# A change to a kernel

A Trainium2 kernel in Tile. Each change is traced through the code before it is run; then its result is given, and at the end why.

## The inputs

From the reference program:

~~~python
D_MODEL = 2048
BATCH = 1
SEQ = 512
DEPTH = 2
DEC_BATCH = 1
DEC_SEQ = 64
PAST_LEN = 512
CHUNK = 64
N_AB = (DEPTH + 1) // 2
N_C = DEPTH // 2
D_A = D_MODEL // 2
G_A = 4
C_A = D_A // G_A
MLP_CHUNK = 128
D_B = D_MODEL // 2
HEAD_B = 64
H_B = D_B // HEAD_B
R_W = 64
R_A = 64
D_B_SHIFT = 3 * D_B + R_W + R_A
HEAD_C = 128
H_C = D_MODEL // (2 * HEAD_C)
D_C = H_C * 2 * HEAD_C
Q_BLOCK = 128
P_AB = 3 * D_A + D_B_SHIFT + D_B
P_C = 4 * D_C
DEEPNORM_ALPHA = (2 * DEPTH) ** 0.25
DEEPNORM_BETA = (8 * DEPTH) ** -0.25
LN_EPS = 1e-5
GN_EPS_B = 64e-5
SUBLN_EPS = 1e-5
kernel_name = "hybrid_streaming_gmlp_rwkv7_diffattn_step"
_first_inputs = setup_inputs
~~~

The reference program's inputs, by name, type and shape:

~~~text
x_prompt: float32 [1, 512, 2048]
x_sample: float32 [1, 64, 2048]
state_b_shift: float32 [1, 1, 3200]
state_b_wkv: float32 [1, 1, 16, 64, 64]
cache_c_k: float32 [1, 1, 512, 8, 2, 128]
cache_c_v: float32 [1, 1, 512, 8, 256]
ab_w_in: float32 [1, 2048, 7296]
ab_a_ln_g: float32 [1, 1024]
ab_a_ln_b: float32 [1, 1024]
ab_a_ws: float32 [1, 4, 128, 128]
ab_a_bs: float32 [1, 4, 128]
ab_b_mu: float32 [1, 3200]
ab_b_w0: float32 [1, 1024]
ab_b_w2: float32 [1, 64, 1024]
ab_b_a0: float32 [1, 1024]
ab_b_a2: float32 [1, 64, 1024]
ab_b_kk: float32 [1, 1024]
ab_b_ka: float32 [1, 1024]
ab_b_rk: float32 [1, 16, 64]
ab_b_lnx_g: float32 [1, 1024]
ab_b_lnx_b: float32 [1, 1024]
ab_w_out: float32 [1, 2048, 2048]
ab_ln_g: float32 [1, 2048]
ab_ln_b: float32 [1, 2048]
c_w_in: float32 [1, 2048, 8192]
c_lam_q1: float32 [1, 128]
c_lam_k1: float32 [1, 128]
c_lam_q2: float32 [1, 128]
c_lam_k2: float32 [1, 128]
c_subln_g: float32 [1, 256]
c_w_out: float32 [1, 2048, 2048]
c_ln_g: float32 [1, 2048]
c_ln_b: float32 [1, 2048]
~~~

## The kernel

This version passes the check below. Parts that the changes do not touch are left out, as marked.

~~~python
import math
from contextlib import ExitStack
import numpy as np
import concourse.bass as bass
import concourse.tile as tile
from concourse import mybir
from concourse._compat import with_exitstack
F32 = mybir.dt.float32
F32R = mybir.dt.float32r
AF = mybir.ActivationFunctionType
ALU = mybir.AluOpType
AX = mybir.AxisListType
# ... lines 13 to 46 left out
class Engines:
    def __init__(self):
        self.pe = 0.0
        self.free, self.made, self.left, self.ring = {}, {}, {}, {}
# ... lines 51 to 53 left out
    def cost(self, i, eng, outs, ins):
        n = max([math.prod(c for _, c in ap[1:]) for _, ap, _ in outs + ins] or [0])
        op = i.opcode
        if eng == "PE":
# ... lines 58 to 69 left out
        if eng == "Activation":
            ns = 190 + 0.85 * n
            if op == "Activation":
                f = str(i.func).split(".")[-1]
# ... lines 74 to 77 left out
        if eng == "Pool":
# ... lines 79 to 86 left out
    def record(self, i):
        eng = str(i.engine).split(".")[-1]
        acc = lambda l: [(o.bass_ap.tensor, o.ap, o.dtype) for o in l if hasattr(o, "bass_ap")]
        outs, ins = acc(i.outs), acc(i.ins)
        if not outs:
            return
        at = self.pe if eng == "PE" else self.free.get(eng, 0.0)
        for x, _, _ in ins:
            at = max(at, self.made.get(x.name, 0.0) + 40)
        for x, _, _ in outs:
            if x.name not in self.made:
                tag = getattr(x, "tag", None)
                if tag is not None:
                    r = self.ring.setdefault(tag, [])
                    r.append(x.name)
                    b = (getattr(x, "bufs", None) or x.tag_meta.bufs) if x.tag_meta else 1
                    if len(r) > b:
                        at = max(at, self.made.get(r[-b - 1], 0.0), self.left.get(r[-b - 1], 0.0))
        if i.opcode == "DMACopy":
            self.free[eng] = at + 500
            end = at + 500 + (5000 if min(ap[-1][1] for _, ap, _ in outs + ins) <= 64 else 2600)
        elif eng == "PE":
            self.pe = at + self.cost(i, eng, outs, ins)
            end = self.pe + 260
        else:
            ns = self.cost(i, eng, outs, ins)
            if eng in self.port and not any(x.space == PSUM for x, _, _ in outs + ins):
                for a, b in sorted(self.port["Pool" if eng == "DVE" else "DVE"]):
                    if a <= at < b:
                        at = b
                self.port[eng] = self.port[eng][-7:] + [(at, at + ns)]
            end = self.free[eng] = at + ns
            end += 30
        for x, _, _ in ins:
            self.left[x.name] = max(self.left.get(x.name, 0.0), end)
        for x, _, _ in outs:
            self.made[x.name] = max(self.made.get(x.name, 0.0), end)
class Flow:
    def __init__(self):
        self.t = 0.0
        self.sides = []
# ... lines 128 to 136 stand in the diff
                at.append(e.free.get("Activation", 0.0) - act)
            return max(at + [e.pe]) - e.pe
        return left
    def once(self, cond):
        return lambda: 0.0 if cond() else math.inf
    def add(self, gen, after=0.0):
        h = [self.t + after, gen, None]
        self.sides.append(h)
        return h
    def later(self, ns, emit):
        def gen():
            if callable(ns):
                yield ns
            emit()
            yield 0, 0
        self.add(gen(), 0 if callable(ns) else ns)
    def step(self, h):
        try:
            r = next(h[1])
            h[2] = r if callable(r) else None
            pe_ns, lat = (0, 0) if callable(r) else r
            self.t += pe_ns
            h[0] = self.t + lat
        except StopIteration:
            self.sides.remove(h)
    def tick(self, ns):
        self.t += ns
        for h in list(self.sides):
            if h in self.sides and h[0] <= self.t and (h[2] is None or h[2]() <= 0):
                self.step(h)
    def until(self, cond):
        while not cond():
            h = min(self.sides, key=lambda s: max(s[0], self.t + (s[2]() if s[2] else 0)))
            late = h[2]() if h[2] else 0.0
            assert late < math.inf
            self.t = max(self.t, h[0])
            self.step(h)
    def drain(self, *hs):
        self.until(lambda: not any(h in self.sides for h in hs) if hs else not self.sides)
# ... lines 176 to 180 left out
def hybrid_step(ctx: ExitStack, tc: tile.TileContext, a: dict, o: list):
# ... lines 182 to 184 left out
    F = Flow()
    nc.push_inst_callback(F.eng.record)
# ... lines 187 to 207 left out
    def xtile(part, src_pool=None, name="x"):
        w = TP[part][1] - TP[part][0]
        return (src_pool or xpool).tile([128, 2, w], F32R, tag=f"x{part}", name=f"{name}{part}")
    def copy(eng, out, in_):
        (eng.copy if eng is act else eng.tensor_copy)(out, in_)
    def affine(eng, out, in_, scale, bias=None):
        if eng is act:
            act.activation(out=out, in_=in_, func=AF.Identity, scale=scale, **({} if bias is None else {"bias": bias}))
        else:
            eng.tensor_scalar(out=out, in0=in_, scalar1=scale, scalar2=bias, op0=ALU.mult,
                              **({} if bias is None else {"op1": ALU.add}))
    def split(x, src, hi, lo):
        copy(hi, x[:, 0, :], src)
        lo.tensor_tensor(out=x[:, 1, :], in0=src, in1=x[:, 0, :].bitcast(F32), op=ALU.subtract)
    def to_tokens(src, part, c0=0):
# ... lines 223 to 232 left out
    def to_features(src, part, f0, m0=0):
# ... lines 234 to 249 left out
                k = 4 * U.qorder[i % 4]
                sp.dma_start(out=r, in_=Wv[:, k:k + 4, U.n0:U.n0 + 128])
            else:
                k = 4 * U.qorder[2 * U.half + i % 4 // 2] + 2 * (i % 2)
                sp.dma_start(out=wide(r), in_=Wv[:, k:k + 2, U.n0:U.n0 + 256])
            wstate["raw"][i] = r
            wstate["dma"] += 1
    def w_conv(upto):
        while wstate["conv"] <= upto and wstate["conv"] < 4 * len(units):
            i = wstate["conv"]
            w_dma(i)
            r = wstate["raw"].pop(i)
            wh = wsp.tile([128, 4, 128], F32R, name="wh")
            wl = wsp.tile([128, 4, 128], F32R, name="wl")
            act.copy(wh, r)
            eng = pool if (i % 4) in units[i // 4].pool_lo else dve
            eng.tensor_tensor(out=wl, in0=r, in1=wh.bitcast(F32), op=ALU.subtract)
            wstate["ws"][i] = (wh, wl)
            wstate["ws"].pop(i - 4, None)
            wstate["conv"] += 1
            w_dma(i + RAW - 1)
    done = [0]
    prog = set()
    hq = []
    def run_half(u, U):
        if U.half == 0:
            hq[:] = [pp.tile([128, 512], F32, tag="p", name="p")[:, 0:256], ps("p1")[:, 0:256]]
        for c in range(4):
            i = 4 * u + c
            if c % 2 == 0:
                w_conv(i + 1)
            wh, wl = (wide(w) for w in wstate["ws"][i])
            for kk in range(2):
                x = U.x(0, 4 * U.qorder[2 * U.half + c // 2] + 2 * (c % 2) + kk)
                first, last = U.half + c + kk == 0, U.half and c == 3 and kk == 1
                for t in range(2):
                    ts = slice(128 * t, 128 * t + 128)
                    pe.matmul(hq[t], x[:, 0, ts], wh[:, kk, :], start=first, stop=False)
                    F.tick(256 / 2.35)
                    pe.matmul(hq[t], x[:, 1, ts], wh[:, kk, :], start=False, stop=False)
# ... lines 290 to 296 stand in the diff
    def run_unit():
        u = done[0]
        U = units[u]
        if U.half is not None:
            run_half(u, U)
            done[0] += 1
            return
        pt = {}
        for hp in range(2):
            i = 4 * u + 2 * hp
            ahead = {(0, 0): i + 2, (0, 4): i + 3}
            if i:
                w_conv(i + 1)
            else:
                w_conv(0)
                ahead = {(0, 1): 1, (1, 0): 2, (1, 4): 3}
            for pi, part in enumerate(U.parts):
                c0, c1 = TP[part]
                if part not in pt:
                    pt[part] = pp.tile([128, 512], F32, tag="p", name="p")
                out = pt[part][:, 0:c1 - c0]
                for kk in range(8):
                    wh, wl = wstate["ws"][i + kk // 4]
                    x = U.x(part, 4 * U.qorder[2 * hp + kk // 4] + kk % 4)
                    pe.matmul(out, wh[:, kk % 4, :], x[:, 0, :], start=(hp == 0 and kk == 0), stop=False)
                    F.tick((c1 - c0) / 2.35)
                    pe.matmul(out, wh[:, kk % 4, :], x[:, 1, :], start=False, stop=False)
                    F.tick((c1 - c0) / 2.35)
                    pe.matmul(out, wl[:, kk % 4, :], x[:, 0, :], start=False, stop=(hp == 1 and kk == 7))
                    if (pi, kk) in ahead:
                        w_conv(ahead[pi, kk])
                    prog.add((u, part, 4 * U.qorder[2 * hp + kk // 4] + kk % 4))
                    F.tick((c1 - c0) / 2.35)
                if hp == 1:
                    U.evac(part, out)
        done[0] += 1
    l0 = ctx.enter_context(ExitStack())
    lp = l0.enter_context(tc.tile_pool(name="lp", bufs=1))
    ap_ = l0.enter_context(tc.tile_pool(name="ap", bufs=2))
# ... lines 336 to 347 left out
    xseq = [(part, 8 * hf + k) for hf in range(2) for part in range(2) for k in range(8)]
    def x_prep():
        for part, k in xseq:
            q = to_features(XT[part, k // 4], part, 128 * (k % 4), MP[part][0])
            x = xtile(part)
            split(x, q, act, dve)
# ... lines 354 to 379 left out
    def got(d):
        def get(part, k):
            F.until(lambda: (part, k) in d)
            return d[part, k]
        return get
# ... lines 385 to 401 left out
    for hd in range(8):
# ... lines 403 to 410 left out
    for part in range(2):
# ... lines 412 to 414 left out
    with tc.tile_pool(name="xld", bufs=4) as xlp:
        for hf in range(2):
            for part in range(2):
                for g in (2 * hf, 2 * hf + 1):
# ... lines 419 to 453 left out
        def ev_va(j, part, p):
            if part == 0:
                vft[j] = ap_.tile([128, T], F32, tag="af", bufs=4, name="vf")
                vtt[j] = ap_.tile([128, 5, 128], F32, tag="at", name="vt")
            act.copy(vft[j][:, TP[part][0]:TP[part][1]], p)
            F.add(va_post(j, part))
        def gated(j):
            vt = ap_.tile([128, 5, 128], F32, tag="at", name="vn")
# ... lines 462 to 672 left out
    def prepare(g):
        w2 = LOADS[g][0]
        yield F.once(lambda: 24 in ready)
        yield F.need(w2, TW, act=600)
# ... lines 677 to 691 left out
        for ms, ch in (((0, 1), (0, 4)), ((2, 3, 4), (4, 9))):
# ... lines 693 to 698 left out
            act.activation(out=EP[:, ch[0]:ch[1], :], in_=qv, func=AF.Exp, scale=-DEC)
            act.activation(out=EN[:, ch[0]:ch[1], :], in_=qv[:, :, 1:65], func=AF.Exp, scale=DEC)
        yield F.once(lambda: 8 + g in ready)
        k = HT[8 + g]
        yield F.need(k, act=600)
        sq = fp.tile([128, T], F32, tag="f", name="sq")
        act.activation(out=sq, in_=k, func=AF.Square, scale=KKV[:, g:g + 1])
        yield F.need(sq, dve=1000)
        sqs = hi_lo(sq)
        yield F.need(dve=1000)
# ... lines 709 to 711 left out
        yield F.need(sqs[1], dve=800, act=1500)
# ... lines 713 to 718 left out
        yield F.need(dve=1000)
# ... lines 720 to 723 left out
        yield F.once(lambda: g in ready)
        r = HT[g]
        yield F.need(km, r, dve=1000)
        rkm = fp.tile([128, T], F32, tag="f", name="rkm")
        dve.scalar_tensor_tensor(out=rkm, in0=r, scalar=RKV[:, g:g + 1], in1=km, op0=ALU.mult, op1=ALU.mult)
        yield F.need(dve=1000)
        PRE[g] = (EP, EN, kk, nb, km, rkm)
    def rwkv(g):
# ... lines 732 to 740 left out
        yield F.need(dve=2000)
# ... lines 742 to 744 left out
        yield F.need(dve=2000)
# ... lines 746 to 777 left out
        yield F.need(dve=2000)
# ... lines 779 to 787 left out
        yield F.need(st, dve=1500)
# ... lines 789 to 796 left out
        yield F.need(rkms[1], dve=1500)
# ... lines 798 to 803 left out
        for t in range(1, 16):
# ... lines 805 to 807 left out
            dve.tensor_reduce(out=XX[:, t, 0:t], in_=pr[:, 0:t, 0:t], axis=AX.X, op=ALU.add)
# ... lines 809 to 819 left out
        yield F.need(X16, early=-2000)
# ... lines 821 to 823 left out
        yield F.need(PT, V16, dve=2000)
# ... lines 825 to 843 left out
        for cs in ((8, 0), (1,), (2,), (3,), (4,), (5,), (6,), (7,)):
# ... lines 845 to 852 left out
            yield F.need(ZB, *R1.values(), dve=2000)
# ... lines 854 to 889 left out
    def normalise(g, yq, yq8, bon):
# ... lines 891 to 896 left out
        dve.tensor_reduce(out=mn[:, 0:8], in_=yv, axis=AX.X, op=ALU.add)
        dve.tensor_reduce(out=mn[:, 8:9], in_=y8, axis=AX.X, op=ALU.add)
# ... lines 899 to 902 left out
        yield F.need(y2, dve=400)
        dve.tensor_reduce(out=va_, in_=y2, axis=AX.X, op=ALU.add)
        act.activation(out=va_, in_=va_, func=AF.Sqrt, scale=1.0 / 64, bias=EPS[:, 1:2])
        yield F.need(va_, dve=400)
        dve.reciprocal(out=va_, in_=va_)
        dve.tensor_tensor(out=yd, in0=yd, in1=va_.to_broadcast([128, 9, 64]), op=ALU.mult)
        yield F.need(yd, dve=800)
# ... lines 910 to 923 left out
        yield F.need(dve=400)
# ... lines 925 to 937 left out
    def branch_b():
        for g in range(8):
# ... lines 940 to 942 left out
            yield F.once(lambda: g in PRE and 16 + g in ready)
            yield from rwkv(g)
    def reload(src, dst, part, order, pool_, last, ahead, pace):
# ... lines 946 to 956 left out
        for i, k in enumerate(order):
            yield F.once(lambda: (last, part, i) in prog and (i < 15 or part or a_done))
            yield F.need(ts[i] if i in ts else GT[7], dve=1000, act=1500)
            x = xtile(part)
            split(x, (ts.pop(i) if i in ts else GT[7])[:, 0:c1 - c0], act, dve)
            dst[part, k] = x
            yield F.need(x, early=pace)
            load(i + ahead)
    hb = F.add(branch_b())
    while done[0] < n_l0 - 1:
        run_unit()
    F.drain(hb)
    F.until(lambda: free["g"] >= 7)
    kord = [4 * q + i for q in order0 for i in range(4)]
    hr = F.add(reload(Y0, YK, 0, kord, fp, n_l0 - 1, 8, 0))
    q = ps()
    for s in range(2):
        pe.transpose(q[:25, 128 * s:128 * s + 128], HL[:, s, :], ident)
    hl = fp.tile([25, 2, 128], F32, tag="t5", bufs=1, name="hl")
    dve.tensor_copy(hl, q[:25, 0:256].rearrange("p (s f) -> p s f", s=2))
    sp.dma_start(out=o[2][0, 0].rearrange("(n p) -> n p", p=128), in_=hl[:, 0, :])
    sp.dma_start(out=o[4][0, 0].rearrange("(n p) -> n p", p=128), in_=hl[:, 1, :])
    run_unit()
    X1 = [dram.tile([128, T], F32, name=f"x1_{k}") for k in range(16)]
    def norm_stats(z, zst, zmv, part, n):
        for i, m in enumerate(MP[part]):
            r = rows(m)
            dve.bn_stats(out=zst[:r, i, n // 4, :], in_=z[:r, i, 128 * n - 384:128 * n + 128])
        if n == 15:
            for i, m in enumerate(MP[part]):
                r = rows(m)
                dve.bn_aggr(out=zmv[:r, i, :], in_=zst[:r, i, :, :].rearrange("p a b -> p (a b)"))
            act.activation(out=zmv[:, :, 1:2], in_=zmv[:, :, 1:2], func=AF.Sqrt, bias=EPS[:, 0:1])
            dve.reciprocal(out=zmv[:, :, 1:2], in_=zmv[:, :, 1:2])
    zt, zst, zmv = {}, {}, {}
    def z_tiles(zp, part, n=4):
        nm = len(MP[part])
        zt[part] = zp.tile([128, nm, 2048], F32, name=f"z{part}")
        zst[part] = zp.tile([128, nm, n, 6], F32, name=f"zst{part}")
        zmv[part] = zp.tile([128, nm, 2], F32, name=f"zmv{part}")
        pool.memset(zmv[part], 1.0)
        if part and n == 4:
            pool.memset(zt[part][64:128, 2, :], 0.0)
    P = {}
    XR = {}
    def post0t(n, p):
        z = zt[0]
        cs = slice(256 * n, 256 * n + 256)
# ... lines 1005 to 1010 stand in the diff
            yield from normed0(0)
    def post0(n, ot, xr):
        yield F.need(ot, xr, dve=1500)
        q0, q1 = to_tokens(ot, 1)
        z = zt[1]
        dve.scalar_tensor_tensor(out=z[:, 0:2, 128 * n:128 * n + 128], in0=xr[:, 0:2, :], scalar=ALPHA, in1=q0,
                                 op0=ALU.mult, op1=ALU.add)
        dve.scalar_tensor_tensor(out=z[:64, 2, 128 * n:128 * n + 128], in0=xr[:64, 2, :], scalar=ALPHA, in1=q1,
                                 op0=ALU.mult, op1=ALU.add)
        if n % 4 == 3:
            yield F.need(dve=1500)
            norm_stats(z, zst[1], zmv[1], 1, n)
        if n == 15:
            yield from normed0(1)
# ... lines 1025 to 1046 stand in the diff
        xr = P["w2"].tile([128, 3, 128], F32, tag="xr1", name="xr")
        cs = slice(128 * n, 128 * n + 128)
        sp.dma_start(out=xr[:, 0:2, :], in_=xp_ap[256:512, cs].rearrange("(t p) d -> p t d", p=128))
        sp.dma_start(out=xr[:64, 2, :], in_=xs_ap[:, cs])
        XR[1, n] = xr
    def z_load(n):
        cs = slice(256 * n, 256 * n + 256)
        sp.dma_start(out=zt[0][:, :, cs], in_=xp_ap[0:256, cs].rearrange("(t p) d -> p t d", p=128))
    def ev_out0t(n, p):
        if n == 0:
            F.drain(hr)
            l0.close()
            P["le"] = ctx.enter_context(ExitStack())
            P["x1"] = P["le"].enter_context(tc.tile_pool(name="x1p", bufs=16))
            P["e1"] = P["le"].enter_context(tc.tile_pool(name="e1", bufs=1))
            P["zx"] = ctx.enter_context(ExitStack())
            P["zp"] = P["zx"].enter_context(tc.tile_pool(name="zp0", bufs=1))
            P["w2"] = P["zx"].enter_context(tc.tile_pool(name="w20", bufs=2))
            z_tiles(P["zp"], 0)
            z_load(0)
            z_load(1)
            F.add(reload(Y0, YK, 1, kord, P["w2"], n_l0 - 1, 2, 0))
        if n < 6:
            z_load(n + 2)
        if n == 7:
            z_tiles(P["zp"], 1)
            xr_load(0)
        F.add(post0t(n, p))
    def ev_out0(n, p):
        if n < 15:
            xr_load(n + 1)
        ot = P["w2"].tile([128, 320], F32, tag="rt", name="ot")
        act.copy(ot, p)
        F.add(post0(n, ot, XR.pop((1, n))))
    def xtile1():
        return P["x1"].tile([128, 2, 256], F32R, tag="x0", name="x1_0")
    Y1 = [dram.tile([128, T], F32, name=f"y1_{k}") for k in range(16)]
# ... lines 1084 to 1090 stand in the diff
        else:
            eng.tensor_scalar(out=out, in0=p, scalar1=QSCALE, scalar2=None, op0=ALU.mult)
    def ev_q(hd, j, part, p):
# ... lines 1094 to 1103 stand in the diff
        scaled(act, hi, px)
        dve.scalar_tensor_tensor(out=lo, in0=px, scalar=QSCALE, in1=hi.bitcast(F32), op0=ALU.mult, op1=ALU.subtract)
        scaled(dve, QT[hd, j][:, c0:c0 + pf.shape[1]], pf)
    def ev_k(hd, j, part, p):
        c0, c1 = TP[part]
        if part == 0:
            F.until(lambda: l1done["core"] >= hd - 1)
            KT[hd, j] = P["e1"].tile([128, T], F32, tag=f"kT{j}", name="kT")
        act.copy(KT[hd, j][:, c0:c1], p)
        hi, lo = (x[:, c0:c0 + 256] for x in KX[j])
        act.copy(hi, p[:, 0:256])
        pool.tensor_tensor(out=lo, in0=KT[hd, j][:, c0:c0 + 256], in1=hi.bitcast(F32), op=ALU.subtract)
        if part:
            F.add(k_post(hd, j))
    def k_post(hd, j):
        yield F.need(KT[hd, j], dve=1000)
        kt = P["a1"].tile([128, 5, 128], F32, name="kt", bufs=2)
        for part, (q0, q1) in enumerate([to_tokens(KT[hd, j], part, TP[part][0]) for part in range(2)]):
            m0 = MP[part][0]
            dve.tensor_copy(kt[:, m0:m0 + 2, :], q0)
            if part:
                act.copy(kt[:64, 4, :], q1)
        yield F.need(kt)
        sp.dma_start(out=o[7][0, 0, :, hd, j, :].rearrange("(m p) d -> p m d", p=128), in_=kt[:, 0:4, :])
        sp.dma_start(out=o[9][0, 0, :, hd, j, :], in_=kt[:64, 4, :])
    def ev_v(hd, e, part, p):
        c0, c1 = TP[part]
        if part == 0:
            VTt[hd, e] = P["e1"].tile([128, T], F32, tag="vT", bufs=2, name="vT")
        act.copy(VTt[hd, e][:, c0:c1], p)
        if part:
            F.until(lambda: l1done["core"] >= hd - 1)
            if e == 0:
                VT[hd] = P["a1"].tile([128, 5, 2, 256], F32R, name="V")
                pool.memset(VT[hd][64:128, 4, :, :].bitcast(F32), 0.0)
            F.add(v_post(hd, e))
    def v_post(hd, e):
        yield F.need(VTt[hd, e], dve=800)
        V = VT[hd]
        es = slice(128 * e, 128 * e + 128)
        vt = P["a1"].tile([128, 5, 128], F32, tag="kt", bufs=2, name="vt")
        for part, (q0, q1) in enumerate([to_tokens(VTt[hd, e], part, TP[part][0]) for part in range(2)]):
# ... lines 1146 to 1159 left out
    def ev_g(hd, e, part, p):
        c0, c1 = TP[part]
        if part == 0:
            F.until(lambda: l1done["fin"] >= hd - 2)
# ... lines 1164 to 1167 left out
    def lam_setup():
# ... lines 1169 to 1177 left out
        dve.tensor_reduce(out=le, in_=lr[:, 4:6, :], axis=AX.X, op=ALU.add)
# ... lines 1179 to 1186 left out
    def cached_v(hd):
        src = a["cache_c_v"][0, 0, :, hd, :].rearrange("(m p) e -> p m e", p=128)
        for hf in range(2):
            ms = slice(2 * hf, 2 * hf + 2)
# ... lines 1191 to 1193 left out
            for i in range(2):
                x = VC[2 * hf + i]
                dve.tensor_copy(x[:, 0, :], vr[:, i, :])
            yield F.need(x)
            for i in range(2):
                x = VC[2 * hf + i]
# ... lines 1200 to 1205 left out
    def core(hd):
# ... lines 1207 to 1226 left out
        yield from cached_v(hd)
        yield F.once(lambda: not (hd not in vready))
# ... lines 1229 to 1233 left out
        def scores(i):
            nk = 128 * (i + 1)
            yield F.need(*qT, *kT, *QX[hd % 2][0], *QX[hd % 2][1], *KX[0], *KX[1], dve=1000, act=1000)
            Pt = a2.tile([128, 2, 512], F32, tag="P", name="P")
            mx = a2.tile([128, 2], F32, name="mx")
            sm = a2.tile([128, 2], F32, name="sm")
            qs = [ps("sc"), ps("sc")]
            for j, q in enumerate(qs):
                if i == 0:
                    pe.matmul(q[:, 0:nk], qT[j][:, 0:128], kT[j][:, 0:nk], start=True, stop=True)
                else:
                    qh, ql = (x[:, 128 * i - 128:128 * i] for x in QX[hd % 2][j])
                    three(q[:, 0:nk], qh, ql, [x[:, 0:nk] for x in KX[j]], True, True)
            for j, q in enumerate(qs):
                dve.memset(q[0:64, nk - 64:nk], -1e30)
                dve.tensor_reduce(out=mx[:, j:j + 1], in_=q[:, 0:nk], axis=AX.X, op=ALU.max, negate=True)
                act.activation(out=Pt[:, j, 0:nk], in_=q[:, 0:nk], func=AF.Exp, bias=mx[:, j:j + 1],
                               accum_out=sm[:, j:j + 1])
            yield F.need(Pt, sm, dve=1000)
            rs = a2.tile([128, 2], F32, name="rs", bufs=3)
            dve.reciprocal(out=rs, in_=sm)
            dve.scalar_tensor_tensor(out=rs[:, 1:2], in0=rs[:, 1:2], scalar=NL, in1=sm[:, 0:1], op0=ALU.mult,
                                     op1=ALU.mult)
            dve.scalar_tensor_tensor(out=Pt[:, 0, 0:nk], in0=Pt[:, 1, 0:nk], scalar=rs[:, 1:2], in1=Pt[:, 0, 0:nk],
                                     op0=ALU.mult, op1=ALU.add)
            st[i] = (Pt, rs)
        def values(i):
            nk = 128 * (i + 1)
            at, rs = st.pop(i)
            yield F.need(at, dve=1000)
            q = ps("aT")
            for m in range(i + 1):
                pe.transpose(q[:, 128 * m:128 * m + 128], at[:, 0, 128 * m:128 * m + 128], ident)
            aT = a1.tile([128, 2, 512], F32R, name="aT")
            act.copy(aT[:, 0, 0:nk], q[:, 0:nk])
            dve.tensor_tensor(out=aT[:, 1, 0:nk], in0=q[:, 0:nk], in1=aT[:, 0, 0:nk].bitcast(F32), op=ALU.subtract)
            yield F.need(aT, V, dve=1000)
            q = ps("ov")
            for m in range(i + 1):
                three(q[:, 0:256], aT[:, 0, 128 * m:128 * m + 128], aT[:, 1, 128 * m:128 * m + 128],
                      (V[:, m, 0, :], V[:, m, 1, :]), m == 0, m == i)
            act.activation(out=O[:, i, :], in_=q[:, 0:256], func=AF.Square, scale=rs[:, 0:1], accum_out=ss[:, i:i + 1])
            affine(dve, O[:, i, :], q[:, 0:256], rs[:, 0:1])
        def sample_scores():
            yield F.need(kcT, *qT, *kT, dve=1000)
            q0, q1 = ps("s0"), ps("s1")
            for j in range(2):
                pj = slice(64 * j, 64 * j + 64)
                pe.matmul(q0[pj, :], qT[j][:, 128:192], kcT[:, j, :], start=True, stop=True)
                pe.matmul(q1[pj, 0:64], qT[j][:, 128:192], kT[j][:, 512:576], start=True, stop=True)
            Pt = a2.tile([128, T + 64], F32, tag="P", name="Ps")
            pool.memset(Pt[:, T:], 0.0)
            mx = a2.tile([128, 2], F32, name="mx")
            sm = a2.tile([128, 2], F32, name="sm")
            dve.tensor_reduce(out=mx[:, 0:1], in_=q0, axis=AX.X, op=ALU.max, negate=True)
            dve.tensor_reduce(out=mx[:, 1:2], in_=q1[:, 0:64], axis=AX.X, op=ALU.max, negate=True)
            dve.tensor_tensor(out=mx[:, 0:1], in0=mx[:, 0:1], in1=mx[:, 1:2], op=ALU.min)
            act.activation(out=Pt[:, 0:512], in_=q0, func=AF.Exp, bias=mx[:, 0:1], accum_out=sm[:, 0:1])
            act.activation(out=Pt[:, 512:576], in_=q1[:, 0:64], func=AF.Exp, bias=mx[:, 0:1], accum_out=sm[:, 1:2])
            dve.tensor_tensor(out=sm[:, 0:1], in0=sm[:, 0:1], in1=sm[:, 1:2], op=ALU.add)
            dve.reciprocal(out=sm[:, 0:1], in_=sm[:, 0:1])
            dve.tensor_tensor(out=sm[64:128, 0:1], in0=sm[64:128, 0:1], in1=NL[64:128], op=ALU.mult)
            rr = a1.tile([128, 64], F32, name="rr")
            dve.tensor_scalar(out=rr, in0=IC, scalar1=sm[:, 0:1], scalar2=None, op0=ALU.mult)
            st["s"] = (Pt, rr)
        def sample_values():
            Pt, rr = st.pop("s")
            yield F.need(Pt, rr, dve=1000)
            q = ps("aTs")
            for m in range(5):
                pe.matmul(q[:, 64 * m:64 * m + 64], Pt[:, 128 * m:128 * m + 128], rr, start=True, stop=True)
            aT = a1.tile([128, 2, 512], F32R, tag="aT", name="aTs")
            cs = slice(0, 320)
            dve.tensor_copy(aT[:, 0, cs], q[:, cs])
            dve.tensor_tensor(out=aT[:, 1, cs], in0=q[:, cs], in1=aT[:, 0, cs].bitcast(F32), op=ALU.subtract)
            yield F.need(aT, V, *VC, dve=1000)
            q = ps("ovs")
            for m in range(5):
                cs = slice(64 * m, 64 * m + 64)
                v = VC[m] if m < 4 else V[:, 4]
                three(q[:64, 0:256], aT[:, 0, cs], aT[:, 1, cs], (v[:, 0, :], v[:, 1, :]), m == 0, m == 4)
            act.activation(out=O[:64, 4, :], in_=q[:64, 0:256], func=AF.Square, accum_out=ss[:64, 4:5])
            dve.tensor_copy(O[:64, 4, :], q[:64, 0:256])
# ... lines 1317 to 1328 stand in the diff
    def final(hd):
        yield F.once(lambda: not (hd not in sgready or (hd > 5 and l1done["cache"] < 7)))
        O, ss = OT.pop(hd)
        yield F.need(ss, O, dve=800)
        act.activation(out=ss, in_=ss, func=AF.Sqrt, scale=1.0 / 256, bias=EPS[:, 0:1])
        dve.reciprocal(out=ss, in_=ss)
        for m in range(5):
            n = rows(m)
            dve.tensor_scalar(out=O[:n, m, :], in0=O[:n, m, :], scalar1=ss[:n, m:m + 1], scalar2=1.0 - LAM_INIT,
                              op0=ALU.mult, op1=ALU.mult)
        for part in range(2):
            c0, c1 = TP[part]
            for e in range(2):
                k = 2 * hd + e
                yield F.need(O, SG[hd, e], dve=1000)
                qf = to_features(O, part, 128 * e)
                y = P["a2"].tile([128, c1 - c0], F32, tag=f"y{part}", name="y")
                dve.scalar_tensor_tensor(out=y, in0=qf, scalar=SUBG[:, e:e + 1], in1=SG[hd, e][:, c0:c1],
                                         op0=ALU.mult, op1=ALU.mult)
                direct = part == 0 and hd > 5
                if direct:
                    x = xtile(0)
                    split(x, y, dve, dve)
                    ZK[0, k] = x
                else:
                    F.later(F.need(y), lambda k=k, y=y, c0=c0, c1=c1: sp.dma_start(out=Y1[k][:, c0:c1], in_=y))
        l1done["fin"] = hd
    def attention():
        yield from lam_setup()
        for hd in range(8):
            yield from core(hd)
            if hd < 6:
                yield from final(hd)
            else:
                hf = F.add(final(hd))
        yield F.once(lambda: not (hf in F.sides))
    E.update(out0=ev_out0, out0t=ev_out0t, q=ev_q, k=ev_k, v=ev_v, g=ev_g)
    while done[0] < n_l0 + 32 + len(first):
        run_unit()
    F.drain()
    P["zx"].close()
    l1 = ctx.enter_context(ExitStack())
    P["a1"] = l1.enter_context(tc.tile_pool(name="a1", bufs=1))
    P["a2"] = l1.enter_context(tc.tile_pool(name="a2", bufs=2))
    ha = F.add(attention())
    def reload0():
        ts = {}
        def load(k):
# ... lines 1377 to 1391 stand in the diff
        w = P["w3"]
        ts = {}
        def load(k):
            if k < 16:
                ts[k] = w.tile([128, 320], F32, tag="rt", name="t")
                sp.dma_start(out=ts[k], in_=Y1[k][:, 256:576])
        yield 0, 4100
        load(0)
        load(1)
        yield 0, 12000
        for k in range(16):
            yield F.need(ts[k], dve=1000)
            x = xtile(1)
            split(x, ts.pop(k), dve, pool)
            ZK[1, k] = x
            yield F.need(x)
            load(k + 2)
            yield 0, 1200
    def xr1_load(part, n):
        c0, c1 = TP[part]
        XR[part, n] = P["w3"].tile([128, c1 - c0], F32, tag=f"xr{part}", name="xr")
        sp.dma_start(out=XR[part, n], in_=X1[n][:, c0:c1])
    def post1(n, part, p):
        c0, c1 = TP[part]
        yield F.need(XR[part, n], p, dve=1500)
        ot = P["w3"].tile([128, c1 - c0], F32, tag=f"ot{part}", name="ot")
        dve.scalar_tensor_tensor(out=ot, in0=XR.pop((part, n)), scalar=ALPHA, in1=p, op0=ALU.mult, op1=ALU.add)
        yield F.need(ot, dve=1500)
        q0, q1 = to_tokens(ot, part)
        z = zt[part]
        if part:
            yield from last1(n, z, q0, q1)
            return
        dve.tensor_copy(z[:, 0:2, 128 * n:128 * n + 128], q0)
        if n % 4 == 3:
            yield F.need(dve=1000)
            norm_stats(z, zst[part], zmv[part], part, n)
        if n == 15:
            yield 0, 0
            mv, GB = zmv[part], P["GB"]
            for i, m in enumerate(MP[part]):
                r = rows(m)
                dve.scalar_tensor_tensor(out=mv[:r, i, 0:1], in0=mv[:r, i, 0:1], scalar=-1.0, in1=mv[:r, i, 1:2],
                                         op0=ALU.mult, op1=ALU.mult)
            for i, m in enumerate(MP[part]):
                r = rows(m)
                for hf in range(4):
                    cs = slice(512 * hf, 512 * hf + 512)
                    act.activation(out=z[:r, i, cs], in_=z[:r, i, cs], func=AF.Identity, scale=mv[:r, i, 1:2],
                                   bias=mv[:r, i, 0:1])
                    dve.tensor_tensor(out=z[:r, i, cs], in0=z[:r, i, cs], in1=GB[:r, 0, cs], op=ALU.mult)
                    eng = dve if hf == 3 else pool
                    eng.tensor_tensor(out=z[:r, i, cs], in0=z[:r, i, cs], in1=GB[:r, 1, cs], op=ALU.add)
                    yield 0, 10100
                    if hf % 2:
                        F.add(store1(z, part, i, m, hf), 0)
# ... lines 1448 to 1457 left out
    def last1(n, z, q0, q1):
        st, mv, GB = zst[1], zmv[1], P["GB"]
        cs = slice(128 * n, 128 * n + 128)
        tiles = ((128, 0, q0[:, 0, :]), (128, 1, q0[:, 1, :]), (64, 2, q1))
        for r, i, q in tiles:
            dve.bn_stats(out=st[:r, i, n, :], in_=q)
        if n == 14:
            act.activation(out=P["HL"][:, 0, :].bitcast(F32), in_=P["MR"][:, 0, 5:6], func=AF.Sqrt)
        dve.tensor_tensor(out=z[:, 0:2, cs], in0=q0, in1=GB[:, 0:1, cs].to_broadcast([128, 2, 128]), op=ALU.mult)
        dve.tensor_tensor(out=z[:64, 2, cs], in0=q1, in1=GB[:64, 0, cs], op=ALU.mult)
        yield 3 * 108, 0
        if n < 15:
            return
        for r, i, q in tiles:
            dve.bn_aggr(out=mv[:r, i, :], in_=st[:r, i, :, :].rearrange("p a b -> p (a b)"))
        act.activation(out=mv[:, :, 1:2], in_=mv[:, :, 1:2], func=AF.Sqrt, bias=EPS[:, 0:1])
        dve.reciprocal(out=mv[:, :, 1:2], in_=mv[:, :, 1:2])
        MR, RT, hl = P["MR"], P["RT"], P["HL"]
        dve.scalar_tensor_tensor(out=mv[:, :, 0:1], in0=mv[:, :, 0:1], scalar=-1.0, in1=mv[:, :, 1:2],
                                 op0=ALU.mult, op1=ALU.mult)
        dve.tensor_copy(hl, mv[:, :, 0:1])
        dve.tensor_copy(MR[:, :, 0:4:2], hl.bitcast(F32).to_broadcast([128, 3, 2]))
        dve.tensor_tensor(out=MR[:, :, 1:4:2], in0=mv[:, :, 0:1].to_broadcast([128, 3, 2]),
                          in1=hl.bitcast(F32).to_broadcast([128, 3, 2]), op=ALU.subtract)
        q = ps()
        for i in range(3):
            pe.transpose(q[0:6, 128 * i:128 * i + 128], MR[:, i, :], ident)
        act.copy(RT, q[0:6, 0:384].rearrange("p (i t) -> p i t", i=3))
        for i, m in enumerate(MP[1]):
            r = rows(m)
            for hf in range(4):
                cs = slice(512 * hf, 512 * hf + 512)
                q = ps()
                pe.matmul(q[:r, :], RT[:, i, 0:r], P["GR"][:, cs], start=True, stop=True)
                dve.scalar_tensor_tensor(out=z[:r, i, cs], in0=z[:r, i, cs], scalar=mv[:r, i, 1:2], in1=q[:r, :],
                                         op0=ALU.mult, op1=ALU.add)
                if i == 0 or hf % 2:
                    F.add(store1(z, 1, i, m, hf, 512 if i == 0 else 1024), 0)
                yield 430, 0
    def store1(z, part, i, m, hf, w=1024):
        r = rows(m)
        cd = slice(512 * hf + 512 - w, 512 * hf + 512)
        dst = o[0][0, 128 * m:128 * m + 128, cd] if m < 4 else o[1][0, :, cd]
        sp.dma_start(out=dst, in_=z[:r, i, cd])
        yield 0, 0
# ... lines 1503 to 1509 stand in the diff
            P["w3"] = ctx.enter_context(tc.tile_pool(name="w21", bufs=2))
            F.add(reload1())
            P["GB"] = P["zp"].tile([128, 2, 2048], F32, name="GB")
        if n == 0 and part == 0:
            for t in range(2):
                z_tiles(P["zp"], t, 16 if t else 4)
            xr1_load(0, 0)
        if part == 0 and n == 11:
            P["MR"] = P["zp"].tile([128, 3, 6], F32, name="MR")
            P["RT"] = P["zp"].tile([6, 3, 128], F32R, name="RT")
            P["HL"] = P["zp"].tile([128, 3, 1], F32R, name="HL1")
            pool.memset(P["MR"][:, :, 4:6], 1.0)
            P["GR"] = P["zp"].tile([6, 2048], F32R, name="GR")
            gr = P["zp"].tile([6, 2048], F32, name="gr")
            sp.dma_start(out=gr[0:4, :], in_=a["c_ln_g"].to_broadcast([4, 2048]))
            sp.dma_start(out=gr[4:6, :], in_=a["c_ln_b"].to_broadcast([2, 2048]))
            F.add(round_rows(gr))
        if n < 15 or part == 0:
            xr1_load(*((part, n + 1) if n < 15 else (1, 0)))
        if 4 <= n < 12 and part == 0:
            cs = slice(512 * (n % 4), 512 * (n % 4) + 512)
            sp.dma_start(out=P["GB"][:, n // 4 - 1, cs],
                         in_=a["c_ln_g" if n < 8 else "c_ln_b"][0:1, cs].to_broadcast([128, 512]))
        F.add(post1(n, part, p))
    E["out1"] = ev_out1
    while done[0] < len(units):
        run_unit()
    F.drain()
_INS = ["x_prompt", "x_sample", "state_b_shift", "state_b_wkv", "cache_c_k", "cache_c_v", "ab_w_in", "ab_a_ln_g",
        "ab_a_ln_b", "ab_a_ws", "ab_a_bs", "ab_b_mu", "ab_b_w0", "ab_b_w2", "ab_b_a0", "ab_b_a2", "ab_b_kk",
        "ab_b_ka", "ab_b_rk", "ab_b_lnx_g", "ab_b_lnx_b", "ab_w_out", "ab_ln_g", "ab_ln_b", "c_w_in", "c_lam_q1",
        "c_lam_k1", "c_lam_q2", "c_lam_k2", "c_subln_g", "c_w_out", "c_ln_g", "c_ln_b"]
_OUTS = [(1, 512, 2048), (1, 64, 2048), (1, 1, 3200), (1, 1, 16, 64, 64), (1, 1, 3200), (1, 1, 16, 64, 64),
         (1, 1, 64, 1024), (1, 1, 512, 8, 2, 128), (1, 1, 512, 8, 256), (1, 1, 64, 8, 2, 128), (1, 1, 64, 8, 256)]
def kernel(**inputs):
    import concourse.bacc as bacc
    from concourse.bass_utils import run_bass_kernel_spmd
    nc = bacc.Bacc("TRN2", target_bir_lowering=False, num_devices=1)
    arrays = {f"in_{n}": np.ascontiguousarray(inputs[n]) for n in _INS}
# ... lines 1549 to 1556 left out
~~~

## The check

Each version is built for the chip and then run in the instruction-level simulator with its race detector on. The run must end, and the outputs must be finite and agree with the reference within bounds. A version can fail by a data race, a semaphore race, a deadlock, NaN or inf, wrong values, a read of memory that it has not written, or a refusal by the build. The simulator fills memory that was never written with NaN and refuses most reads of bytes that still belong to an earlier tile. Tile gives a tile its slot at its first write; tiles of one tag take their slots in the order in which the code first writes them, while other ready work may be reordered; a deadlock over slots is found when the kernel is built. The race detector takes semaphore waits and drains, with what follows from them, as order. Queue order serves between TensorE's matmuls and transposes, except in the row-tile case below; on another engine it does not order a compute instruction's write after an earlier compute instruction's read, whatever the distance. It also counts as data races, when nothing orders them, two engines on one PSUM bank and 32-partition quadrant, reads included; two matmuls from different row tiles of one tiling mode into one bank and quadrant; and two Pool instructions in which different Q7 cores both read or both write the same 16 partitions, the cores being counted from each operand's start partition. A wait on an engine's compute instruction covers its earlier compute instructions. Most reads of SBUF or PSUM bytes last written under another tensor's name are refused, padding included.

## Change 1, to the kernel above

~~~diff
--- before.py
+++ after.py
@@ -128,9 +128,9 @@
         self.eng = Engines()
     def need(self, *tiles, dve=None, act=None, early=0):
         e = self.eng
-        names = [x.tensor.name for x in tiles]
+        names = [x if isinstance(x, float) else x.tensor.name for x in tiles]
         def left():
-            at = [e.made.get(n, 0.0) - early for n in names]
+            at = [(n if isinstance(n, float) else e.made.get(n, 0.0)) - early for n in names]
             if dve is not None:
                 at.append(e.free.get("DVE", 0.0) - dve)
             if act is not None:
@@ -290,7 +290,7 @@
                     F.tick(256 / 2.35)
                     pe.matmul(hq[t], x[:, 0, ts], wl[:, kk, :], start=False, stop=bool(last))
                     if kk == 0 and t == 0:
-                        w_conv(i + 2)
+                        w_conv(i + 3)
                     F.tick(256 / 2.35)
         if U.half:
             U.evac(list(hq))
@@ -1005,6 +1005,7 @@
         yield F.need(zt[0] if n == 0 else p[0], dve=1500)
         for t in range(2):
             dve.scalar_tensor_tensor(out=z[:, t, cs], in0=z[:, t, cs], scalar=ALPHA, in1=p[t], op0=ALU.mult, op1=ALU.add)
+            yield F.need(dve=600)
         if n % 2:
             norm_stats(z, zst[0], zmv[0], 0, 2 * n + 1)
         if n == 7:
@@ -1025,22 +1026,29 @@
     def normed0(part):
         z = zt[part]
         mv = zmv[part]
-        for hf in range(4):
-            yield F.need(mv, dve=1000)
+        def scale(hf):
             for i, m in enumerate(MP[part]):
                 r = rows(m)
                 cs = slice(512 * hf, 512 * hf + 512)
                 dve.tensor_scalar(out=z[:r, i, cs], in0=z[:r, i, cs], scalar1=mv[:r, i, 0:1],
                                   scalar2=mv[:r, i, 1:2], op0=ALU.subtract, op1=ALU.mult)
-            yield 0, 9000 if part == 0 else 0
+            return F.eng.made[z.tensor.name]
+        yield F.need(mv, dve=2000)
+        done_ = scale(0)
+        for hf in range(4):
+            yield 0, 8000 if part == 0 else 0
+            now = done_
             for k in range(4 * hf, 4 * hf + 4):
-                yield F.need(z, dve=1200, act=1200)
+                if k % 4 == 1 and hf < 3:
+                    yield F.need(dve=1500)
+                    done_ = scale(hf + 1)
+                yield F.need(now, dve=2500, act=1800)
                 q = to_features(z, part, 128 * k, MP[part][0])
                 c0, c1 = TP[part]
                 t = P["w2"].tile([128, 320], F32, tag="ot", bufs=5, name="x1t")[:, 0:c1 - c0]
                 affine(act, t, q, LNG[:, k:k + 1], LNB[:, k:k + 1])
                 x = xtile(1) if part else xtile1()
-                split(x, t, dve, pool)
+                split(x, t, *((act, dve) if part else (dve, pool)))
                 XJ[part, k] = x
                 F.later(F.need(t), lambda k=k, t=t: sp.dma_start(out=X1[k][:, c0:c1], in_=t))
     def xr_load(n):
@@ -1084,7 +1092,7 @@
     QT, KT, VTt, VT, SG, OT = {}, {}, {}, {}, {}, {}
     QX, KX, VC = [], [], []
     vready, sgready = [], []
-    l1done = {"core": -1, "fin": -1, "cache": -1}
+    l1done = {"core": -1, "fin": -1, "cache": -1, "vc": -1}
     def scaled(eng, out, p):
         if eng is act:
             act.activation(out=out, in_=p, func=AF.Copy, scale=QSCALE)
@@ -1094,10 +1102,10 @@
         if part == 0:
             if hd + j == 0:
                 X = [xtile(0, name="qkv") for _ in range(16)]
-                VC.extend(X[:4])
-                X = [x.rearrange("p a t -> p (a t)") for x in X[4:]]
-                QX.extend([[X[0:2], X[2:4]], [X[4:6], X[6:8]]])
-                KX.extend([X[8:10], X[10:12]])
+                VC.extend(X[4:8])
+                X = [x.rearrange("p a t -> p (a t)") for x in X]
+                QX.extend([[X[0:2], X[2:4]], [X[8:10], X[10:12]]])
+                KX.extend([X[12:14], X[14:16]])
             QT[hd, j] = P["e1"].tile([128, 192], F32, tag=f"qT{j}", bufs=2, name="qT")
         pf, px, c0 = (p[:, 0:128], p[:, 128:256], 0) if part == 0 else (p[:, 256:320], p[:, 0:256], 128)
         hi, lo = (x[:, c0:c0 + px.shape[1]] for x in QX[hd % 2][j])
@@ -1317,12 +1325,21 @@
         yield from scores(0)
         yield from scores(1)
         yield from values(0)
-        yield from scores(2)
-        yield from values(1)
-        yield from sample_scores()
-        yield from values(2)
-        yield from scores(3)
-        yield from sample_values()
+        if hd == 7:
+            yield from sample_scores()
+            yield from sample_values()
+            l1done["vc"] = 7
+            yield from scores(2)
+            yield from values(1)
+            yield from values(2)
+            yield from scores(3)
+        else:
+            yield from scores(2)
+            yield from values(1)
+            yield from sample_scores()
+            yield from values(2)
+            yield from scores(3)
+            yield from sample_values()
         l1done["cache"] = hd
         yield from values(3)
         l1done["core"] = hd
@@ -1377,15 +1394,16 @@
             if k < 12:
                 ts[k] = P["a2"].tile([128, 256], F32, tag="rl", name="t")
                 sp.dma_start(out=ts[k], in_=Y1[k][:, 0:256])
-        yield F.once(lambda: l1done["cache"] >= 7)
+        yield F.once(lambda: l1done["core"] >= 6)
         load(0)
         load(1)
         for k in range(12):
+            yield F.once(lambda: k < 4 or l1done["vc" if k < 8 else "cache"] >= 7)
             yield F.need(ts[k], dve=1000)
             x = xtile(0)
             split(x, ts.pop(k), dve, dve)
             ZK[0, k] = x
-            yield F.need(x)
+            yield F.need(x, early=300)
             load(k + 2)
     hr0 = F.add(reload0())
     def reload1():
@@ -1503,7 +1521,7 @@
     def ev_out1(n, part, p):
         c0, c1 = TP[part]
         if n == 0 and part == 0:
-            F.drain(ha, hr0)
+            F.drain()
             l1.close()
             P["le"].close()
             P["zp"] = ctx.enter_context(tc.tile_pool(name="zp1", bufs=1))
~~~

### Trace

Step 1. The hunks, in order.
- `need`: a float may stand in for a tile.
- `run_half`: the lookahead goes from `w_conv(i + 2)` to `w_conv(i + 3)` (tags wh, wl and the raw ring).
- `post0t`: a yield inside `for t in range(2)`, between the reads of `p[0]` and `p[1]` (PSUM).
- `normed0`: scaling moves into `scale(hf)`, run one quarter ahead; `split` uses act, dve for part 1.
- `l1done` gains "vc".
- `ev_q`: the 16 x0 tiles are regrouped.
- `core`: for hd 7 the sample steps come before scores(2).
- `reload0`: starts at core 6, is gated per group, and uses `early=300`.
- `ev_out1`: drains all sides.

Step 2. `need`. `F.eng.made[z.tensor.name]` is the only float source. In `record`, `at` begins as `self.pe` or `self.free.get(eng, 0.0)`, both floats, so `end` is a float and `isinstance(x, float)` holds. Could the key be missing? `scale` has just emitted writes to z, and `record` stores `self.made[x.name]` for every output. The existing `need(z)` uses the same name. This only paces emission; Tile makes the semaphores.

Step 3. `w_conv(i + 3)`. Can it drop a pair still needed? `wstate["ws"].pop(i - 4, None)` runs with the converted index. At chunk i, converting i+3 pops i-1, whose matmuls are all emitted. Chunk i's own `wh, wl` were taken before.
- First trip, i=4u: `w_conv(i+1)` finds that done or does it, then 4u+2 and 4u+3 follow.
- Middle, c=1: converts 4u+4, pops 4u.
- Last, c=3: converts 4u+6, pops 4u+2, keeps 4u+3.

If `run_unit` follows, its `w_conv(i+1)` and `(0,0): i+2` are no-ops. The bound `< 4 * len(units)` stops the end. The size of the wsp pool is in left-out lines. `run_unit` already converts i+3 while i and i+1 are still read by a second part, so four pairs live at once is an existing demand. With fewer slots the conversion would wait on matmuls of earlier pairs.

Step 4. `post0t` yield. Could a new accumulation overwrite `p[1]` before its read? `U.evac(list(hq))` hands over a copy, and the next half unit asks for new tiles. The old tile's release depends on all its accessors, the later-emitted DVE read included. The new matmul therefore waits for it, and that DVE op reads only z and `p[1]`.

Could `norm_stats` for odd n be emitted before unit n-1's second add? One output takes two halves of 48 matmuls at about 109 ns, roughly 10 µs, while the yield waits only for DVE backlog under 600 ns. The order holds by a wide margin.

Step 5. `normed0`. Are all quarters scaled before they are transposed? `scale(0)` runs first. At k=1, 5, 9, `scale(1)`, `scale(2)`, `scale(3)` run. Quarter 1 is read from k=4, quarter 2 from k=8, quarter 3 from k=12. No quarter is scaled twice: `hf < 3` excludes k=13. The scaled columns differ from those being read, and Tile tracks the tensor either way. `now` is taken before `done_` changes, so it names the right quarter; it is only pacing.

`split(x, t, act, dve)` becomes `act.copy` and `dve.tensor_tensor` on SBUF operands. Both are legal, and both tensors are on partitions 0 to 127 from the same start.

Step 6. Regrouped tiles. `VC.extend(X[4:8])` precedes the rearrange, so VC keeps its [128,2,256] shape for `x[:, 0, :]`. After it, QX[0] is X[0:4], QX[1] is X[8:12], KX is X[12:16]. 4+4+4+4 = 16, disjoint, each a flat 512 columns. QX uses columns 0 to 383 and KX 0 to 511, as before.

Step 7. `reload0` slots. 16 live tiles hold tag x0 (its depth is set in a left-out line); each new ZK tile needs one released.
- k=0..3, at core ≥ 6: QX[0] serves even heads through `QX[hd % 2]`, and the last is 6. `l1done["core"] = hd` follows all scores of head 6, so X[0..3] have no later accessor.
- k=4..7, after "vc" = 7: VC's last readers are in `sample_values` of head 7, emitted before that line. `cached_v(7)` comes earlier in the same core.
- k=8..11, after cache = 7: QX[1] and KX are last read in `scores(3)`, emitted before that line.
- k=12..15: `final` for hd 6 and 7 waits for `l1done["cache"] < 7` to be false.

At every point the number of ZK tiles emitted is at most the number of tiles whose readers are all emitted. Does it matter which slot is taken? KX may be first written before VC, so a strict ring over first writes could ask ZK 4 to wait for KX. Slots, however, come from a free pool of released tiles, so a freed VC slot serves.

The loop variable in `lambda: k < 4 or ...` is read while the generator is suspended at that k. `load(k + 2)` reuses an rl slot whose reader, the split of k, is already emitted.

Step 8. Is Y1 written before `load`? `attention` runs `final(hd)` to its end for hd < 6 before core 6, so Y1[0] to Y1[11] are produced by then. Their stores sit in `F.later(F.need(y))`, which fire soon after y is made, and a whole core passes before `core` reaches 6. The Tile dependency then orders load after store.

Step 9. Head 7's order and the tag "P", two slots. scores(0) takes one, scores(1) the other; values(0) frees the first. sample_scores takes it and sample_values frees it. scores(2) comes while scores(1)'s tile is still live. Does it wait for values(1), which is emitted later? Only under a strict ring; the free pool has the sample's released slot. At most two are live throughout: values(1) and values(2) free both before scores(3). The `r[-b - 1]` ring in `Engines` is an estimate and places nothing.

rs has three slots and at most two live. aT has one and each use finishes before the next starts.

Are the sample operands ready earlier? core has passed `cached_v(hd)` and the vready gate before any score, so VC and V are written. Lines 1207 to 1226, where kcT is presumably set up, also come before scores(0). O and ss row 4 do not depend on the other rows.

Step 10. `F.drain()` in `ev_out1`. Could a side wait for something that only the main loop gives, making `assert late < math.inf` fire? Sides left then are attention, the finals, reload0 and pending Y1 stores. "vc", "cache" and "core" are all set by attention itself, and `hf` ends by its own progress. `reload1` is added only afterwards. Draining all also emits the Y1 stores before `l1.close()` and before `reload1` reads them.

Step 11. Weighing. No step gives a certain fault. The riskiest new access is the early slot use: ZK 4 to 7 over VC's slots, and scores(2) taking a P slot while scores(1) is live. They are closed by `l1done["vc"] = 7` standing after `sample_values`, and by slots coming from a free pool. The residual risk is a deadlock if slots were handed out strictly in rotation. The forecast is a pass.

Verdict before the run: it passes the check (chance of passing: 82 in 100).

### Result

The version passed the check. It also gave the right result on a Trainium2 chip.

## Why change 1 passed

A near version deadlocked:

~~~text
DeadlockException: Deadlock detected!
  line 1571, in kernel: with tile.TileContext(nc) as tc:
~~~

From that version to this one:

~~~diff
--- before.py
+++ after.py
@@ -1522,5 +1522,5 @@
         c0, c1 = TP[part]
         if n == 0 and part == 0:
-            F.drain(ha, hr0)
+            F.drain()
             l1.close()
             P["le"].close()
~~~

The most fragile place is the closing of the attention pools in `ev_out1`. `final` creates `y` in `P["a2"]` and leaves its store to a separate side: `F.later(F.need(y), ...)`. The attention generator ends once the last `hf` is gone, so `F.drain(ha, hr0)` can return while such a store, or the separately added `final(6)`, is still unissued. `l1.close()` and `P["le"].close()` then end the pools, and the `zp1` and `w21` pools are opened.

The near version differs only in `F.drain(ha, hr0)` against `F.drain()`, and its message is `Deadlock detected!` while the kernel is built. It names no pair. A likely cycle: loads such as `xr1_load` wait for space that `y` still holds, and the store that would release `y` is issued later on the same SP queue. `F.drain()` runs until no side remains, so every reader of the old tiles is issued before the pools close.

The older kernel has the narrow drain too. There `reload0` began only at `l1done["cache"] >= 7` and paced twelve tiles, so it likely outlasted the last stores; this change starts it at `l1done["core"] >= 6`. That comparison is not run. The rule comes from the code and the message.

The trace in hindsight. The forecast was right. Step 10 decides it: "Draining all also emits the Y1 stores before `l1.close()`" is the protection. It does not say that leaving them out gives a deadlock, and step 11 ranks slot use as riskier.

The counts hold: 48 matmuls a half, 16 regrouped tiles, at most two live P tiles.

The pass settles the doubts of steps 7 and 9 about strict rotation, and the expiry of a wait in step 10. Step 3 (wsp depth) and step 7 (x0 depth) rested on left-out lines; step 9 presumed the kcT setup in them. Step 8's store timing is an estimate.

To carry over. When a change alters which generators finish last, check that every deferred store reading a pool's tiles is issued before that pool is closed and its space reopened, and not only that the named generators have ended.
